# A change to a kernel

A Trainium2 kernel in Tile. Each change is traced through the code before it is run; then its result is given, and at the end why.

## The inputs

From the reference program:

~~~python
D_MODEL = 1024
BATCH = 1
SEQ = 256
DEPTH = 2
F32 = jnp.float32
CTX_LEN = 256
GRID_W = 64
N_EVEN = (DEPTH + 1) // 2
N_ODD = DEPTH // 2
N_MOD = 6
NORM_EPS = 1e-6
ML_HEADS = 4
ML_DH = 128
ML_W = ML_HEADS * ML_DH
ML_CHUNK = 64
AT_HEADS = 8
AT_KV = 2
AT_G = AT_HEADS // AT_KV
AT_DH = 64
AT_W = AT_HEADS * AT_DH
AT_KVW = AT_KV * AT_DH
Q_BLOCK = 128
ROPE_THETA = 10000.0
ROPE_NF = AT_DH // 4
EV_SPLITS = (ML_W, 2 * ML_W, 3 * ML_W, 4 * ML_W, 4 * ML_W + 4 * ML_HEADS,
             4 * ML_W + 4 * ML_HEADS + AT_W, 4 * ML_W + 4 * ML_HEADS + AT_W + AT_KVW)
EV_IN = 4 * ML_W + 4 * ML_HEADS + AT_W + 2 * AT_KVW
EV_MIX = ML_W + AT_W
S5_W = 512
S5_GSIZE = 16
S5_GROUPS = S5_W // S5_GSIZE
S5_N = 64
S5_CHUNK = 128
SSD_HEADS = 8
SSD_P = 64
SSD_W = SSD_HEADS * SSD_P
SSD_G = 2
SSD_N = 128
SSD_CONV = 3
SSD_CHUNK = 128
SSD_CONV_CH = SSD_W + 2 * SSD_G * SSD_N
OD_SPLITS = (S5_W, S5_W + SSD_W, S5_W + SSD_W + SSD_CONV_CH)
OD_MIX = S5_W + SSD_W
MOE_GROUPS = 4
~~~

The reference program's inputs, by name, type and shape:

~~~text
x: float32 [1, 256, 1024]
c: float32 [1, 1024]
ctx: float32 [1, 256, 1024]
c_ctx: float32 [1024]
ada_w: float32 [2, 1024, 6144]
ada_b: float32 [2, 6144]
norm_mix: float32 [2, 1024]
norm_ffn: float32 [2, 1024]
ev_w_in: float32 [1, 1024, 2832]
ev_w_out: float32 [1, 1024, 1024]
ml_gate_b: float32 [1, 16]
ml_norm: float32 [1, 512]
at_q_norm: float32 [1, 64]
at_k_norm: float32 [1, 64]
od_w_in: float32 [1, 1024, 2064]
od_w_out: float32 [1, 1024, 1024]
s5_a_re: float32 [1, 2, 32, 64]
s5_a_im: float32 [1, 2, 32, 64]
s5_log_dt: float32 [1, 2, 32]
s5_b_re: float32 [1, 2, 32, 64, 16]
s5_b_im: float32 [1, 2, 32, 64, 16]
s5_c_re: float32 [1, 2, 32, 16, 64]
s5_c_im: float32 [1, 2, 32, 16, 64]
s5_d: float32 [1, 512]
s5_glu_w: float32 [1, 512, 512]
s5_glu_b: float32 [1, 512]
ssd_conv_w: float32 [1, 3, 1024]
ssd_conv_b: float32 [1, 1024]
ssd_dt_bias: float32 [1, 2, 8]
ssd_a_log: float32 [1, 2, 8]
ssd_d: float32 [1, 8]
ssd_norm: float32 [1, 512]
moe_gr_w: float32 [2, 1024, 4]
moe_gr_b: float32 [2, 4]
moe_er_w: float32 [2, 1024, 16]
moe_er_b: float32 [2, 16]
moe_w_gate: float32 [2, 16, 1024, 512]
moe_w_up: float32 [2, 16, 1024, 512]
moe_w_down: float32 [2, 16, 512, 1024]
~~~

## The kernel

This version passes the check below. Parts that the changes do not touch are left out, as marked.

~~~python
import math
from itertools import chain, cycle
from contextlib import ExitStack, contextmanager
import concourse.bass as bass
import concourse.tile as tile
from concourse import mybir
from concourse._compat import with_exitstack
from concourse.bass import ds
F32 = mybir.dt.float32
F32R = mybir.dt.float32r
BF = mybir.dt.bfloat16
I32 = mybir.dt.int32
U32 = mybir.dt.uint32
AF = mybir.ActivationFunctionType
ALU = mybir.AluOpType
AX = mybir.AxisListType
PSUM = bass.MemoryType.PSUM
DRAM = bass.MemoryType.DRAM
D = 1024
KD = 8
T = 512
NT = 4
EPS = 1e-6
NEG = -1.0e30
class Net:
    def __init__(self, ctx, tc, a):
        self.tc, self.nc, self.a = tc, tc.nc, a
        self.ao, self.lastH = [], {}
        self.n, self.shsc, self.md, self.mcol, self.bgw, self.pools = 0, {}, {}, {}, iter(()), []
        ctx.enter_context(tc.manual_schedule(engines={mybir.EngineType.SP}))
        self.const = ctx.enter_context(tc.tile_pool(name="const", bufs=1))
        self.dr = ctx.enter_context(tc.tile_pool(name="dr", bufs=1, space=DRAM))
    @contextmanager
    def sub(self, name, **sb):
        with self.tc.tile_pool(name=name, bufs=1, reuse_waits="tile") as p:
            self.pools.append((p, sb))
            yield
            self.pools.pop()
    @contextmanager
    def phase(self, name, ps, **sb):
        with self.tc.tile_pool(name=name + "s", bufs=2, reuse_waits="tile") as self.sm, self.sub(name, **sb), \
                self.tc.tile_pool(name=name + "p", bufs=1, space=PSUM, reuse_waits="tile") as self.pp:
            self.npb = ps
            yield
    def nm(self, s):
        self.n += 1
        return f"{s}_{self.n}"
    def t(self, tag, shape, dt=F32):
        p, sb = next(x for x in reversed(self.pools) if tag in x[1])
        if isinstance(sb[tag], str):
            return self.t(sb[tag], shape, dt)
        if not isinstance(sb[tag], int):
            return self.t(next(sb[tag]), shape, dt)
        return p.tile(list(shape), dt, name=self.nm(tag), tag=tag, bufs=sb[tag])
    def skip(self, tag, n):
        for _ in range(n):
            self.t(tag, [128, 1])
    def ps(self, shape=(128, 512), tag="ps", dt=F32):
        if isinstance(self.npb[tag], str):
            tag = self.npb[tag]
        return self.pp.tile(list(shape), dt, name=self.nm("ps"), tag=tag, bufs=self.npb[tag])
    def split(self, hi, lo, src, eng=None):
        self.nc.scalar.copy(hi, src)
        (eng or self.nc.vector).tensor_sub(lo, src, hi.bitcast(F32))
    def mm3(self, p, x, y, first, last):
        mm = self.nc.tensor.matmul
        mm(p, x[0], y[0], start=first, stop=False)
        mm(p, x[0], y[1], start=False, stop=False)
        return mm(p, x[1], y[0], start=False, stop=last)
    def rsqrt(self, out, v, scale=1.0):
        nc, shape = self.nc, list(v.shape)
        i0 = self.sm.tile(shape, I32, name=self.nm("rq"), tag="rqi")
        i1 = self.sm.tile(shape, I32, name=self.nm("rq"), tag="rqj")
        nc.vector.tensor_scalar(i0, v.bitcast(I32), 1, None, op0=ALU.logical_shift_right)
        nc.vector.tensor_scalar(i1, i0, -1.0, float(0x5F3759DF), op0=ALU.mult, op1=ALU.add)
        z, f = i1.bitcast(F32), 1.0
        for it in range(3):
            t = self.sm.tile(shape, F32, name=self.nm("rq"), tag="rqt")
            nc.vector.scalar_tensor_tensor(t, z, 1.0 / (f * f), z, op0=ALU.mult, op1=ALU.mult)
            nc.vector.tensor_mul(t, t, v)
            zn = self.sm.tile(shape, F32, name=self.nm("rq"), tag="rqz")
            nc.vector.scalar_tensor_tensor(zn, t, 3.0, z, op0=ALU.subtract, op1=ALU.mult)
            z, f = zn, f * -2.0
        self.lastR = nc.vector.tensor_scalar(out, z, scale / f, None, op0=ALU.mult)
    def setup(self):
        nc, c = self.nc, self.const
        self.cT = c.tile([128, KD, 32], F32, name="cT")
        craw = c.tile([128, 2, KD], F32, name="craw")
        nc.sync.dma_start(craw[:, 0, :], self.a["c_ctx"].rearrange("(p k) -> p k", k=KD))
        nc.sync.dma_start(craw[:, 1, :], self.a["c"].rearrange("b (p k) -> p (b k)", k=KD))
        jp = self.jp = c.tile([128, 128], F32, name="jp")
        nc.gpsimd.iota(jp, pattern=[[1, 128]], base=0, channel_multiplier=-1,
                       allow_small_or_imprecise_dtypes=True)
        self.ident = c.tile([128, 128], F32, name="ident")
# ... lines 95 to 98 left out
    def load_x(self):
        self.xs = [self.const.tile([128, 2, D], F32, name=self.nm("x"), tag="x", bufs=2) for _ in range(2)]
        return [self.nc.sync.dma_start(self.xs[g], self.a[nm][0].rearrange("(i p) f -> p i f", p=128))
                for g, nm in enumerate(("ctx", "x"))]
    def x(self, i):
        return self.xs[i // 2][:, i % 2, :]
# ... lines 105 to 121 left out
    def ada_a(self, l):
        nc = self.nc
        cols = self.sm.tile([128, 3, KD], F32, name=self.nm("acol"), tag="acol", bufs=1)
# ... lines 125 to 139 left out
        sh = self.const.tile([128, 2, KD], F32, name=self.nm("sh"), tag="shc", bufs=2)
        sc = self.const.tile([128, 2, KD], F32, name=self.nm("sc"), tag="scc", bufs=2)
# ... lines 142 to 149 left out
    def ada_b(self, l):
        nc = self.nc
        self.mcol[l] = self.const.tile([128, 2, 2, KD], F32, name=self.nm("mcol"), tag="mcol", bufs=2)
        md = self.md[l] = self.dr.tile([2, 4096], F32, name=self.nm("mod"))
# ... lines 154 to 175 left out
    def bg(self, n=1000):
        for _ in range(n):
            with self.tc.high_priority():
                if next(self.bgw, self) is self:
                    break
    def after(self, ins, *deps):
        for d in deps:
            self.tc.add_manual_dep(ins.ins, d.ins.name, mybir.DependencyInfo(mybir.DependencyClass.NoSync, mybir.DependencyReason.DATA),
                                   reason="slots")
    def bcast(self, md, r, v, *hold):
        t = self.t("s4", [128, D])
        ap = md[r:r + 1, v * D:(v + 1) * D]
        self.after(self.nc.gpsimd.dma_start(t, ap.to_broadcast([128, D])), *hold)
        return t
    def rstd(self, tiles, ps):
        nc = self.nc
        n = len(tiles)
        ss = self.sm.tile([128, 2, n], F32, name=self.nm("ss"), tag="ss")
# ... lines 194 to 196 left out
        v = self.sm.tile([128, n], F32, name=self.nm("vv"), tag="vv")
        self.firstR = nc.vector.tensor_add(v, ss[:, 0], ss[:, 1])
        nc.vector.tensor_scalar(v, v, 1.0 / D, EPS, op0=ALU.mult, op1=ALU.add)
        r = self.const.tile([128, n], F32, name=self.nm("rstd"), tag="rstd", bufs=2)
# ... lines 201 to 228 left out
    def order(self, ops):
        for a, b in zip(ops, ops[1:]):
            self.after(b, a)
    def h1_tiles(self):
        return [[self.t("hT", [128, 4, T], F32R) for _ in range(2)] for _ in range(2)]
    def h1T(self, out, xT, sh, sc, chunked=False, hold=()):
        nc, (hi, lo) = self.nc, out
        for k in range(KD):
            for g in range(2):
                x, h, l = ((z[k // 4][:, k % 4, :].rearrange("q (s c) -> q s c", s=8)[:, :, 32 * g:32 * g + 32] if chunked else
                            z[k // 4][:, k % 4, 256 * g:256 * g + 256]) for z in (xT, hi, lo))
                nc.scalar.activation(h, x, AF.Identity, bias=sh[:, g, k:k + 1], scale=sc[:, g, k:k + 1])
                self.after(nc.vector.tensor_scalar(x, x, sc[:, g, k:k + 1], sh[:, g, k:k + 1], op0=ALU.mult, op1=ALU.add), *hold[k:k + 1])
                self.lastH[k % 2] = (nc.gpsimd if k % 2 else nc.vector).tensor_sub(l, x, h.bitcast(F32))
        return out
    def hk(self, hT, k, c):
        return [h[k // 4][:, k % 4, c] for h in hT]
ML_H = 4
def e_pieces(d, sb):
    if d == 0:
        return [(0, sb, 4)]
    return [[(1, 0, 1), (None, 2, 4)], [(0, 0, 4)], [(1, 2, 3)], [(0, 2, 4)]][sb]
def pairs(d, tb):
    if d == 0:
        return list(range(tb + 1))
    return [[0, 1], [1], [0, 1, 2, 3], [0, 1, 3]][tb]
class Even(Net):
# ... lines 256 to 280 left out
    def in_w(self, src, c0, c1, eng=None, lo="wl", hold=()):
        src, n = src.rearrange("(p k) f -> p k f", k=KD), c1 - c0
        return self.split_w([(lambda w, k=k: [(w, src[:, k:k + 4, c0:c1])]) for k in (0, 4)], n, ("wh", lo), eng, hold)
    def split_w(self, loads, n, tags, eng=None, hold=()):
        hi, lo = (self.t(t, [128, KD, n], F32R) for t in tags)
        for h, f in enumerate(loads):
            w = self.t("w", [128, 4, n])
            for o, i in f(w):
                self.nc.sync.dma_start(o, i)
            k = slice(4 * h, 4 * h + 4)
            self.ao.append(self.nc.scalar.copy(hi[:, k], w))
            self.after(self.ao[-1], *hold)
            (eng or self.nc.vector).tensor_sub(lo[:, k], w, hi[:, k].bitcast(F32))
        return hi, lo
    def nat(self, p, hT, w, i):
        for k in range(KD):
            self.mm3(p, self.hk(hT, k, slice(i * 128, i * 128 + 128)), [z[:, k, :] for z in w], k == 0, k == KD - 1)
    def tra(self, p, hT, w, c0, t0=0):
        for k in range(KD):
            self.mm3(p, [z[:, k, c0:c0 + 128] for z in w], self.hk(hT, k, slice(t0, T)), k == 0, k == KD - 1)
    def attn_prep(self, ax, i, qT, kT, va):
        nc = self.nc
        ss = self.sm.tile([128, 10], F32, name=self.nm("qss"), tag="qss")
# ... lines 304 to 307 left out
        v = self.sm.tile([128, 10], F32, name=self.nm("qv"), tag="qv")
        nc.vector.tensor_scalar(v, ss, 1.0 / 64, EPS, op0=ALU.mult, op1=ALU.add)
        rs = self.sm.tile([128, 10], F32, name=self.nm("qrs"), tag="qrs")
# ... lines 311 to 343 left out
    def attn(self, qT, kT, va, mixA):
        nc = self.nc
        for i in range(NT):
            nk = 2 if i < 2 else 4
            po = self.ps(tag="o")
            for g in range(4):
                pt = self.t("s4", [128, 2, 4, 128])
                for kv in range(2):
# ... lines 352 to 354 left out
                    mx = self.sm.tile([128, 4], F32, name=self.nm("mx"), tag="mx", bufs=4)
# ... lines 356 to 375 left out
    def gate_cols(self, ax, i, gp):
        o = gp[:, i, :].rearrange("p (y d h) -> p y d h", y=2, d=2)[:, :, :, 0:4]
        self.nc.vector.tensor_add(o, ax[:, 0:16].rearrange("p (d y h) -> p y d h", d=2, y=2),
                                  self.gateb.rearrange("p (d y h) -> p y d h", d=2, y=2))
    def ml_gates(self, gp):
# ... lines 381 to 393 left out
        F = f
        def scan(o, in0, op0, in1, op1):
            nc.vector.tensor_tensor_scan(o[0:4, :], in0[0:4, :], in1[0:4, :], 0.0, op0=op0, op1=op1)
            r = slice(32, 36)
            nc.vector.tensor_tensor_scan(o[r, 0:256][:, ::-1], in0[r, 0:256][:, ::-1], in1[r, 0:256][:, ::-1], 0.0, op0=op0, op1=op1)
            nc.vector.tensor_tensor_scan(o[r, 256:512][:, ::-1], in0[r, 256:512][:, ::-1], in1[r, 256:512][:, ::-1],
                                         o[r, 0:1], op0=op0, op1=op1)
# ... lines 401 to 411 left out
        cols = self.sm.tile([128, 2, NT, 2, 4], F32, name="gcol", bufs=1)
# ... lines 413 to 417 left out
    def mlstm(self, cols, nM, qT, kT, v1, hh):
        nc = self.nc
        ss = self.sm.tile([128, NT, ML_H], F32, name="mss", bufs=1)
        scr = self.t("scr", [128, 128])
        for h in range(ML_H):
            W = []
            for d in range(2):
# ... lines 425 to 428 left out
                w = self.const.tile([128, 1280], F32, name=self.nm("mW"), tag="x", bufs=2) if h % 2 == 0 else self.t("wh", [128, 1280])
# ... lines 430 to 454 left out
            for tb in range(4):
# ... lines 456 to 462 left out
                den = self.sm.tile([128, 3, 2], F32, name=self.nm("den"), tag="den", bufs=4)
# ... lines 464 to 471 left out
        def fin(mixM):
            v = self.sm.tile([128, NT, ML_H], F32, name="mv", bufs=1)
            nc.vector.tensor_scalar(v, ss, 1.0 / 128, EPS, op0=ALU.mult, op1=ALU.add)
            r = self.sm.tile([128, NT, ML_H], F32, name="mr", bufs=1)
            self.rsqrt(r, v)
            for tb in range(4):
                p = self.ps(tag="b")
                for h in range(ML_H):
                    nc.vector.tensor_scalar(hh[:, tb, h, :], hh[:, tb, h, :], r[:, tb, h:h + 1], None, op0=ALU.mult)
                    nc.tensor.transpose(p[:, h * 128:(h + 1) * 128], hh[:, tb, h, :], self.ident)
                self.split(mixM[0][:, :, tb * 128:(tb + 1) * 128], mixM[1][:, :, tb * 128:(tb + 1) * 128],
                           p.rearrange("p (h t) -> p h t", h=4))
        return fin
    def even(self, hT, bg):
        nc, src = self.nc, self.a["ev_w_in"][0]
        bg = iter(bg)
        qTa, kv = (self.const.tile([128, n, T], F32, name=self.nm("x"), tag="x", bufs=2) for n in (4, 2))
# ... lines 489 to 510 left out
        self.yd = self.dr.tile([2 * T, D], F32, name="yd")
# ... lines 512 to 563 left out
        def mm(p, i, c4):
            for k in range(KD):
                o = self.mm3(p, self.hk(mix, k, slice(i * 128, i * 128 + 128)), [z[:, k, :] for z in ws[c4]], k == 0, k == KD - 1)
            return o
        self.out_proj(mm, 0, range(NT), (self.lastP,))
    def out_proj(self, mm, l, tiles, hold):
# ... lines 570 to 575 left out
        for j, i in enumerate(tiles):
            r = 0 if i < 2 else 1
            ss = self.sm.tile([128, 4], F32, name=self.nm("ss"), tag="ss")
# ... lines 579 to 591 left out
    def layer0(self):
        with self.phase("E", dict(ps=2, a=2, b=2, o=1, d=1), wh=2, wl=2), self.sub("Eh", hT=4), \
                self.sub("E1", s2=6, s4=4, scr=1), self.sub("Em", m8=4), self.sub("Ea", mA=2), \
                self.sub("E2", w=5, og=4, nM=2, ab=1, ag=1, gateb=1, idr=1, kp=1, mk=1, rt=1):
            self.even_consts()
            first = self.ada_a(0)
# ... lines 598 to 608 left out
EVEN_BG = (4, 4, 6, 6, 6, 6, 6, 6, 6, 6, 6)
# ... lines 610 to 623 left out
NE = 16
TAIL = "S0a S0b M0a A0a Ga S1a S1b M1a A1a S2a Gb P0a P1a S2b P0b P1b S3a S3b R0 X0 X1 A2a P2a P2b A3a P3a P3b"
BESIDE = (1, 1, 1, 1, 1, 1, 2, 2, 3, 3, 4, 4, 6, 5, 0, 0)
class Moe(Even):
    def moe_consts(self):
        nc, c = self.nc, self.const
        self.tri = c.tile([128, 128], BF, name="tri")
        nc.vector.tensor_scalar(self.tri, self.jp, 0.0, None, op0=ALU.is_gt)
        self.ones = c.tile([128, 128], BF, name="ones")
        nc.gpsimd.memset(self.ones, 1.0)
        self.slot = c.tile([128, 96], F32, name="slot")
        nc.gpsimd.iota(self.slot, pattern=[[1, 96]], base=1, channel_multiplier=0, allow_small_or_imprecise_dtypes=True)
        self.pcol = c.tile([128, 2], F32, name="pcol")
        nc.gpsimd.iota(self.pcol, pattern=[[1, 2]], base=1, channel_multiplier=2, allow_small_or_imprecise_dtypes=True)
        self.irow = c.tile([128, 4, 16], F32, name="irow")
        nc.gpsimd.iota(self.irow, pattern=[[256, 4], [0, 16]], base=0, channel_multiplier=0, allow_small_or_imprecise_dtypes=True)
        self.w4 = c.tile([128, 4], F32, name="w4")
        nc.gpsimd.iota(self.w4, pattern=[[-1, 4]], base=4, channel_multiplier=0, allow_small_or_imprecise_dtypes=True)
    def first_max(self, v, nt, n):
        nc, s = self.nc, [128, nt, n, 4]
        m = self.sm.tile(s[:3], F32, name=self.nm("fm"), tag="fm")
        nc.vector.tensor_reduce(m, v, axis=AX.X, op=ALU.max)
        k = self.sm.tile(s, F32, name=self.nm("fk"), tag="fk", bufs=1)
        nc.vector.tensor_tensor(k, v, m[:, :, :, None].to_broadcast(s), op=ALU.is_equal)
        nc.vector.tensor_mul(k, k, self.w4[:, None, None, :].to_broadcast(s))
        km = self.sm.tile(s[:3], F32, name=self.nm("fn"), tag="fn", bufs=1)
        nc.vector.tensor_reduce(km, k, axis=AX.X, op=ALU.max)
        oh = self.sm.tile(s, F32, name=self.nm("foh"), tag="foh")
        nc.vector.tensor_tensor(oh, k, km[:, :, :, None].to_broadcast(s), op=ALU.is_equal)
        return oh, m
    def moe_prep(self, l, nt, conds, hold):
        nc = self.nc
        if l == 0:
            self.h2d = self.dr.tile([nt * 128, D], F32, name=self.nm("h2d"))
        else:
            self.hN = self.const.tile([128, nt, D], F32, name=self.nm("x"), tag="x", bufs=2)
        rw = self.sm.tile([128, KD, 20], F32, name=self.nm("rw"), tag="rw", bufs=1)
        nc.sync.dma_start(rw[:, :, 0:4], self.a["moe_gr_w"][l].rearrange("(k p) e -> p k e", k=KD))
        nc.sync.dma_start(rw[:, :, 4:20], self.a["moe_er_w"][l].rearrange("(k p) e -> p k e", k=KD))
        rb = self.sm.tile([128, 20], F32, name=self.nm("rb"), tag="rb", bufs=1)
# ... lines 664 to 667 left out
        for c in conds[::-1]:
            self.rwA[c] = self.sm.tile([128, KD, 20], F32, name=self.nm("rwA"), tag=f"rwA{c}", bufs=1)
# ... lines 670 to 673 left out
            self.rcst[c] = self.sm.tile([128, 20], F32, name=self.nm("rcst"), tag=f"rcst{c}", bufs=1)
# ... lines 675 to 679 left out
        self.lg = self.const.tile([128, nt, 20], F32, name=self.nm("lg"), tag="lg", bufs=1)
    def moe_norm(self, l, j, i, chunk, ss, last):
# ... lines 682 to 688 left out
        xT = self.t("s2", [128, 2, 128])
# ... lines 690 to 696 left out
        if chunk == 0:
            self.h = self.t("s4", [128, D]) if l == 0 else self.hN[:, j, :]
        h = self.h
        if last:
# ... lines 701 to 703 left out
        v = self.sm.tile([128, 2], F32, name=self.nm("vv"), tag="vv")
        nc.vector.tensor_reduce(v[:, 0:1], ss, axis=AX.X, op=ALU.add)
        nc.vector.tensor_scalar(v[:, 1:2], v[:, 0:1], 1.0 / D, EPS, op0=ALU.mult, op1=ALU.add)
        r = self.sm.tile([128, 1], F32, name=self.nm("rstd"), tag="rstd1")
# ... lines 708 to 718 left out
    def route(self, lg, nt):
# ... lines 720 to 723 left out
        e2 = sm.tile([128, nt, 4, 4], F32, name=self.nm("e2"), tag="e2", bufs=1)
# ... lines 725 to 728 left out
        for oh in (oh1[:, :, 1:5], oh2):
            o = sm.tile([128, nt, 16], F32, name=self.nm("OH"), tag="OH")
            nc.vector.tensor_mul(o.rearrange("p n (g i) -> p n g i", g=4), bc(ohg[:, :, :, None], 128, nt, 4, 4), oh)
            OH.append(o)
        sel = sm.tile([128, nt, 16], BF, name=self.nm("sel"), tag="sel")
# ... lines 734 to 740 left out
        self.R1 = sm.tile([128, nt, 16], F32, name=self.nm("R1"), tag="R1", bufs=1)
        nc.vector.scalar_tensor_tensor(self.R1, pr_[:, 0:nt, :], 1.0, sel, op0=ALU.add, op1=ALU.mult)
        cm = sm.tile([128, 2], F32, name=self.nm("cm"), tag="cm")
        nc.vector.tensor_reduce(cm[:, 0:1], pr_[:, nt, :], axis=AX.X, op=ALU.max)
        ci = sm.tile([128, 1], I32, name=self.nm("ci"), tag="ci", bufs=1)
        nc.vector.tensor_copy(ci, cm[:, 0:1])
        ge = sm.tile([128, nt, 4], F32, name=self.nm("ge"), tag="ge", bufs=1)
        nc.vector.tensor_sub(ge, v[:, :, 0], bc(m1[:, :, 0, None], 128, nt, 4))
        nc.scalar.activation(ge, ge, AF.Exp)
        gs = sm.tile([128, 2, nt], F32, name=self.nm("gs"), tag="gs", bufs=1)
        nc.vector.tensor_reduce(gs[:, 0, :], ge, axis=AX.X, op=ALU.add)
        w = self.const.tile([128, 2, nt], F32, name=self.nm("wj"), tag="wj", bufs=1)
        eg = sm.tile([128, nt, 4], F32, name=self.nm("eg"), tag="eg", bufs=1)
# ... lines 754 to 756 left out
        ex = sm.tile([128, nt], F32, name=self.nm("ex"), tag="ex", bufs=1)
# ... lines 758 to 762 left out
    def ranks(self, nt, V=True):
        nc, sm = self.nc, self.sm
        self.V, self.rank = [], []
        for j in range(2):
            t = sm.tile([128, nt, 16], F32, name=self.nm("rt"), tag="rtmp")
            nc.vector.tensor_mul(t, self.OH[j], self.R1)
            rk = sm.tile([128, nt], F32, name=self.nm("rk"), tag="rk")
            nc.vector.tensor_reduce(rk, t, axis=AX.X, op=ALU.add)
            self.rank.append(rk)
            if V:
                v = sm.tile([128, nt, 2, 16], BF, name=self.nm("V"), tag="V")
# ... lines 774 to 776 left out
    def slots(self, nt, C, rnd, tag=""):
        nc, sm = self.nc, self.sm
        p = self.ps([C, 16], "tr")
        for j in range(2):
            for i in range(nt):
                o = sm.tile([128, C], BF, name=self.nm("oh"), tag="ohs", bufs=3)
# ... lines 783 to 785 left out
        gi = sm.tile([C, 2, 16], I32, name=self.nm("gi"), tag="gi" + tag, bufs=1)
        nc.vector.tensor_scalar(gi[:, 0, :], p, 1.0, 0.0, op0=ALU.subtract, op1=ALU.max)
        nc.vector.tensor_scalar(gi[:, 1, :], gi[:, 0, :], 1, None, op0=ALU.logical_shift_right)
        f = sm.tile([C, 2, 16], F32, name=self.nm("ixf"), tag="ixf")
# ... lines 790 to 792 left out
        si = sm.tile([128, 2, 16], I32, name=self.nm("si"), tag="si" + tag, bufs=1)
# ... lines 794 to 797 left out
    def expert_gu(self, l, e, eng=None):
        nc, a = self.nc, self.a
        eng, self.lastD = iter(eng or [nc.sync] * 4), []
        gu = [[self.t("w", [128, 4, 512]) for _ in range(2)] for _ in range(2)]
        for h in range(2):
            for t, nm in zip(gu, ("moe_w_gate", "moe_w_up")):
                self.lastD.append(next(eng).dma_start(t[h], a[nm][l, ds(e, 1)].rearrange("o (p h k) f -> p (o h) k f", h=2, k=4)[:, h]))
        return (lambda k: gu[0][k // 4][:, k % 4, :], lambda k: gu[1][k // 4][:, k % 4, :])
    def expert_d(self, l, e, eng=None):
        nc, a = self.nc, self.a
        wd = [self.t("w", [128, 2, D]) for _ in range(2)]
        for h in range(2):
            self.lastD.append((eng or nc.sync).dma_start(wd[h], a["moe_w_down"][l, ds(e, 1)].rearrange("o (h p k) f -> (o h) p k f", h=2, k=2)[h]))
        return (lambda h, k: wd[h][:, k, :],)
    def expert_w(self, l, e, gu=None, d=None):
        return self.expert_gu(l, e, gu) + self.expert_d(l, e, d)
# ... lines 814 to 819 left out
        xT = self.t("xT", [128, KD, C])
# ... lines 821 to 829 left out
    def expert_up(self, xT, ws, C, tag="s2", ps="gu"):
        nc = self.nc
        wg, wu, _ = ws
        P = self.ps(tag=ps)
        Q = self.ps([128, 256], ps) if C > 64 else None
# ... lines 835 to 848 left out
    def expert_down(self, act, ws, si, C):
        nc, wd = self.nc, ws[2]
        tr = self.ps([128, 384], "tr")
        n1 = 384 if C > 64 else 256
# ... lines 853 to 859 left out
        O = self.ps(tag="o")
        O2 = self.ps([128, 256], "o") if C > 64 else None
        for n in range(4):
            h, kk = divmod(n, 2)
            for j in range(4):
                hf, b = divmod(j, 2)
                nc.tensor.matmul(O[32 * j:32 * j + 32, :], aT[:, n * 64 + 32 * b:n * 64 + 32 * b + 32], wd(h, kk)[:, hf * 512:hf * 512 + 512],
                                 start=(n == 0), stop=(n == 3))
            o = 256 + kk * 64 + 32 * h
            for c in range(4 if C > 64 else 0):
                nc.tensor.matmul(O2[32 * c:32 * c + 32, :], aT[:, o:o + 32], wd(h, kk)[:, c * 256:c * 256 + 256],
                                 start=(n == 0), stop=(n == 3))
        y = self.t("y2", [128, 512])
# ... lines 873 to 878 left out
    def scatter(self, y, idx, n):
        rows = self.yd.rearrange("t (c f) -> (t c) f", f=n)
        st = self.nc.gpsimd.indirect_dma_start(out=rows, out_offset=bass.IndirectOffsetOnAxis(ap=idx, axis=0), in_=y, in_offset=None,
                                               bounds_check=rows.shape[0] - 1, oob_is_err=False)
        for o in self.scats:
            self.tc.declare_no_dep(st.ins, o.ins, reason="rows of other slots")
        self.scats.append(st)
    def overflow(self, l, tiles, C, ci, g=None):
# ... lines 887 to 890 left out
        with self.tc.If(cnt > C):
            self.to_dram(l, nt)
            gt = self.dr.tile([NE, R, C], I32, name=self.nm("gt"))
            st = self.dr.tile([NE, R, 128, nb], I32, name=self.nm("st"))
# ... lines 895 to 899 left out
            with self.tc.For_i(0, NE) as e:
                ws = self.expert_w(l, e)
                gi = self.sm.tile([C, R], I32, name=self.nm("ogi"), tag="ogi", bufs=1)
                nc.gpsimd.dma_start(gi, gt[ds(e, 1)].rearrange("o r c -> c (o r)"))
                si = self.sm.tile([128, R, nb], I32, name=self.nm("osi"), tag="osi", bufs=1)
# ... lines 905 to 911 left out
    def to_dram(self, l, nt):
        nc = self.nc
        self.yd = self.dr.tile([2 * nt * 128, D], F32, name=self.nm("yd"))
        z = self.t("xg", [128, D])
        nc.gpsimd.memset(z, 0.0)
        if l:
            self.ranks(nt)
            self.h2d = self.dr.tile([nt * 128, D], F32, name=self.nm("h2d"))
        for j in range(nt):
            if l:
                nc.sync.dma_start(self.h2d[j * 128:(j + 1) * 128, :], self.hN[:, j, :])
            for k in range(2):
                nc.sync.dma_start(self.yd[j * 256 + 128 * k:j * 256 + 128 * k + 128, :], z)
    def last_rows(self, nt, C):
        nc, e = self.nc, NE - 1
        w = self.sm.tile([128, 2, nt], F32, name=self.nm("wl"), tag="wl", bufs=1)
# ... lines 928 to 930 left out
        S = self.t("s2", [128, 512])
# ... lines 932 to 939 left out
        sc = self.sm.tile([C, 1], F32, name=self.nm("wls"), tag="wls", bufs=1)
        nc.vector.tensor_copy(sc, pw)
        return dst, sc
    def last_down(self, act, wd, C):
# ... lines 944 to 953 left out
        for hf in range(2):
            O = self.ps([C, 512], "o")
            for n in range(4):
                nc.tensor.matmul(O, aT[:, n, :], wd(*divmod(n, 2))[:, 512 * hf:512 * hf + 512], start=(n == 0), stop=(n == 3))
            yield O
    def moe0(self):
        with self.phase("M0", dict(x=1, gu=4, tr=1, o=2, ps="gu"), xg=3, xT=2, s2=4, aT=2, y2=2, y1=2, raw=1, dst="raw", cy="xsT"), \
                self.sub("M0b", wb=5), self.sub("M0a", wa=5, w=chain(["wa"] * 5 + ["v"] * 4, cycle(["wb"] * 5 + ["wa"] * 5))):
            nc, nt, C, l, beside = self.nc, NT, 96, 0, self.odd_tables()
            ws = {0: self.expert_w(l, 0)}
# ... lines 964 to 999 left out
            for j in range(nt):
                self.load_y([ys[j][:, k] for k in range(2)], j)
            halves = [slice(512 * hf, 512 * hf + 512) for hf in range(2)]
            self.vo = vo = {}
            def pre(i):
                y, w = ys[i], self.wj[:, :, i:i + 1]
                nc.scalar.activation(y[:, 0], y[:, 0], AF.Copy, scale=w[:, 0])
                for h, f in zip("ab", halves):
                    z, x = y[:, 0, f], self.x(i)[:, f]
                    vo[f"S{i}{h}"] = nc.vector.scalar_tensor_tensor(z, y[:, 1, f], w[:, 1], z, op0=ALU.mult, op1=ALU.add)
                    vo[f"M{i}{h}"] = (nc.gpsimd if h == "b" or i > 1 else nc.vector).tensor_mul(z, z, g[:, i // 2, f])
                    vo[f"A{i}{h}"] = (nc.gpsimd if h == "b" else nc.vector).tensor_add(x, x, z)
            def post(i, h):
                f, p = halves["ab".index(h)], self.ps(tag="gu")
                x = self.x(i)[:, f]
                nc.tensor.matmul(p, dst[:, i * 128:(i + 1) * 128], yg[:C, i // 2, f], start=True, stop=True)
                vo[f"P{i}{h}"] = nc.vector.tensor_add(x, x, p)
# ... lines 1017 to 1036 left out
    def gate(self, l, r):
        return self.md[l][r:r + 1, 3 * D:4 * D].to_broadcast([128, D])
    def load_y(self, y, j):
        for k in range(2):
            self.nc.sync.dma_start(y[k], self.yd[j * 256:(j + 1) * 256, :].rearrange("(p j) f -> p j f", j=2)[:, k])
    def combine(self, tiles, l, g=None):
        nc, w = self.nc, self.wj
        for j, i in enumerate(tiles):
            y = [self.t("xg", [128, D]) for _ in range(2)]
            self.load_y(y, j)
            r = 0 if i < 2 else 1
            nc.scalar.activation(y[0], y[0], AF.Copy, scale=w[:, 0, j:j + 1])
            nc.vector.scalar_tensor_tensor(y[0], y[1], w[:, 1, j:j + 1], y[0], op0=ALU.mult, op1=ALU.add)
            if g is None:
                nc.sync.dma_start(y[1], self.gate(l, r))
            nc.gpsimd.tensor_mul(y[0], y[0], g[r] if g else y[1])
            nc.vector.tensor_add(self.x(i), self.x(i), y[0])
    def slot_cols(self, nt, w):
# ... lines 1055 to 1057 left out
        for j in range(2):
            for i in range(nt):
                o = sm.tile([128, 2, 64], F32, name=self.nm("oh"), tag="ohc")
                nc.vector.tensor_scalar(o, self.slot[:, None, 0:64].to_broadcast([128, 2, 64]), self.rank[j][:, i:i + 1], None, op0=ALU.is_equal)
                v = sm.tile([128, 2, 16], F32, name=self.nm("vc"), tag="vc")
# ... lines 1063 to 1065 left out
        sc = sm.tile([128, 2, 16], F32, name=self.nm("scol"), tag="scol", bufs=1)
        nc.vector.tensor_copy(sc, p)
        return sc
    def pick(self, e0, nt):
        nc = self.nc
        S = []
# ... lines 1072 to 1076 left out
        xT = self.t("xT", [128, KD, 256])
# ... lines 1078 to 1087 left out
                                             start=(kk == 0 and j == 0 and z == 0), stop=(kk == 1 and j == 1 and z == 1))
                if 1 in js:
                    o = xT[:, 2 * kp:2 * kp + 2, :]
                    if kp % 2:
                        nc.scalar.copy(o, p)
                    else:
                        nc.vector.tensor_copy(o, p)
        return [xT[:, :, 64 * i:64 * i + 64] for i in range(4)]
    def expert_tr(self, act):
        nc = self.nc
        tr = self.ps([128, 256], "o")
        for n in range(4):
            h, kk = divmod(n, 2)
            self.after(nc.tensor.transpose(tr[:, n * 64:n * 64 + 64], act[0][:, h * 256 + kk:(h + 1) * 256:2], self.ident[0:64, 0:64]), self.up)
        aT = self.t("aT", [128, 256])
        nc.vector.tensor_copy(aT, tr)
        return aT
    def expert_out(self, aT, ws, e, sc):
        nc, wd = self.nc, ws[2]
        dst = self.t("D", [128, 256], F32R)
        nc.vector.tensor_scalar(dst, self.trow, sc[:, 0, e:e + 1], None, op0=ALU.is_equal)
        O = self.ps(tag="o")
        for n in range(4):
            h, kk = divmod(n, 2)
            for j in range(4):
                hf, b = divmod(j, 2)
                nc.tensor.matmul(O[32 * j:32 * j + 32, :], aT[:, n * 64 + 32 * b:n * 64 + 32 * b + 32], wd(h, kk)[:, hf * 512:hf * 512 + 512],
                                 start=(n == 0), stop=(n == 3))
        y = [self.t(t, [128, 512], F32R) for t in ("yh", "yl")]
        nc.scalar.activation(y[0], O, AF.Copy, scale=sc[:, 1, e:e + 1])
        nc.vector.scalar_tensor_tensor(y[1], O, sc[:, 1, e:e + 1], y[0].bitcast(F32), op0=ALU.mult, op1=ALU.subtract)
        return y, dst
    def expert_sum(self, r, acc, first, last):
        y, dst = r
        for j in range(len(acc)):
            for z in range(2):
                for hf in range(2):
                    h = slice(64 * hf, 64 * hf + 64)
                    self.nc.tensor.matmul(acc[j][hf], dst[h, j * 128:(j + 1) * 128], y[z][h, :], start=(first and z == 0), stop=(last and z == 1))
    def moe1(self, out):
        nc, nt, C = self.nc, 2, 64
        self.yd = None
        with self.phase("M1", dict(gu=2, x=1, o=1, acc=4, tr="o"), wb=2), self.sub("M1h", hs=2), self.sub("M1e", we=2), \
                self.sub("M1d", xT=2, S=2, s2=3, aT=2, yh=2, yl=2, D=2, tr=1, y2="yh", xg="w", cy="w"), self.sub("M1w", wd=2), \
                self.sub("M1a", wa=6), self.sub("M1c", wc=4, w=cycle(["wc"] * 4 + ["wa"] * 6 + ["wb"] * 2 + ["we"] * 2 + ["wd"] * 2)):
            with self.tc.high_priority(offset=2000):
                ws = {0: self.expert_gu(1, 0, [nc.gpsimd] * 4)}
                ws[1] = self.expert_gu(1, 1)
                ws[0] += self.expert_d(1, 0)
            self.trow = self.t("tr", [128, 256])
            nc.gpsimd.iota(self.trow, pattern=[[1, 256]], base=1, channel_multiplier=0, allow_small_or_imprecise_dtypes=True)
            self.tok1 = self.sm.tile([128, 2], F32, name="tok1", bufs=1)
            nc.gpsimd.iota(self.tok1, pattern=[[128, 2]], base=1, channel_multiplier=1, allow_small_or_imprecise_dtypes=True)
            self.hs = [self.t("hs", [128, nt, D], F32R) for _ in range(2)]
            for j in range(nt):
                for f in (slice(0, 512), slice(512, 1024)):
                    nc.scalar.copy(self.hs[0][:, j, f], self.hN[:, j, f])
                    nc.gpsimd.tensor_sub(self.hs[1][:, j, f], self.hN[:, j, f], self.hs[0][:, j, f].bitcast(F32))
            self.wj, ci = self.route(self.lg, nt)
            xT = self.pick(0, nt)
            sc = self.slot_cols(nt, self.wj)
            acc = [[self.ps(tag="acc") for _ in range(2)] for _ in range(nt)]
            act, res = None, []
            for e in range(NE + 2):
                if e < NE:
                    if e % 4 == 2 and e + 2 < NE:
                        xT += self.pick(e + 2, nt)
                    if 0 < e < NE - 2:
                        ws[e + 1] = self.expert_gu(1, e + 1)
                    if e:
                        ws[e] += self.expert_d(1, e)
                    if e == NE - 2:
                        ws[e + 1] = self.expert_gu(1, e + 1)
                    if e == NE - 1:
                        g = self.t("w", [128, D])
                        nc.sync.dma_start(g, self.md[1][1:2, 3 * D:4 * D].to_broadcast([128, D]))
                prev = act
                if e < NE - 1:
                    act = self.expert_up(xT[e], ws[e], C)
                if 0 < e <= NE:
                    aT = self.expert_tr(prev)
                if e > 1:
                    self.expert_sum(res.pop(0), acc, e == 2, e == NE + 1)
                if 0 < e <= NE:
                    res.append(self.expert_out(aT, ws[e - 1], e - 1, sc))
                if e == NE - 1:
                    act = self.expert_up(xT[e], ws[e], C)
            self.overflow(1, (2, 3), C, ci, {1: g})
            for j in range(nt):
                for hf in range(2):
                    f = slice(512 * hf, 512 * hf + 512)
                    t = self.t("s2", [128, 512])
                    nc.vector.tensor_mul(t, acc[j][hf], g[:, f])
                    x = self.x(2 + j)[:, f]
                    (nc.gpsimd if hf else nc.vector).tensor_add(x, x, t)
                nc.sync.dma_start(out[j * 128:(j + 1) * 128, :], self.x(2 + j))
SH = 8
PI = math.pi
SEGS = 32
SCAN = 4
STEPS = "ISIIISSSIISIIIYSYSYYSYYYYYY"
class Odd(Moe):
    def sm_t(self, shape, tag, dt=F32, bufs=1):
        return self.sm.tile(list(shape), dt, name=self.nm(tag), tag=tag, bufs=bufs)
    def exp_acc(self, out, x):
        nc, sh = self.nc, list(x.shape)
        t = [self.sm_t(sh, f"ea{i}") for i in range(3)]
        ki = self.sm_t(sh, "eai", I32)
        nc.vector.tensor_scalar(t[0], x, -87.0, 87.0, op0=ALU.max, op1=ALU.min)
        nc.vector.tensor_scalar(t[1], t[0], 1.0 / math.log(2.0), 12582912.0, op0=ALU.mult, op1=ALU.add)
        nc.vector.tensor_scalar(t[1], t[1], 12582912.0, None, op0=ALU.subtract)
        nc.vector.scalar_tensor_tensor(t[0], t[1], -0.693359375, t[0], op0=ALU.mult, op1=ALU.add)
        nc.vector.scalar_tensor_tensor(t[0], t[1], 2.12194440e-4, t[0], op0=ALU.mult, op1=ALU.add)
        cs = [1.0 / math.factorial(i) for i in range(8)]
        nc.vector.tensor_scalar(t[2], t[0], cs[7], None, op0=ALU.mult)
        for i in range(6, 0, -1):
            nc.vector.scalar_tensor_tensor(t[2], t[2], cs[i], t[0], op0=ALU.add, op1=ALU.mult)
        nc.vector.tensor_scalar(t[1], t[1], 127.0, None, op0=ALU.add)
        nc.vector.tensor_copy(ki, t[1])
        nc.vector.tensor_scalar(ki, ki, 23, None, op0=ALU.logical_shift_left)
        nc.vector.scalar_tensor_tensor(out, t[2], 1.0, ki.bitcast(F32), op0=ALU.add, op1=ALU.mult)
    def log1p(self, out, e):
        nc, sh = self.nc, list(e.shape)
        z, z2, p = (self.sm_t(sh, f"lp{i}") for i in range(3))
        nc.vector.tensor_scalar(z, e, 2.0, None, op0=ALU.add)
        nc.vector.reciprocal(z2, z)
        nc.vector.tensor_mul(z, e, z2)
        nc.vector.tensor_mul(z2, z, z)
        nc.vector.tensor_scalar(p, z2, 2.0 / 17, None, op0=ALU.mult)
        for i in range(15, 1, -2):
            nc.vector.scalar_tensor_tensor(p, p, 2.0 / i, z2, op0=ALU.add, op1=ALU.mult)
        nc.vector.scalar_tensor_tensor(out, p, 2.0, z, op0=ALU.add, op1=ALU.mult)
    def sincos(self, s, c, th):
        nc, sh = self.nc, list(th.shape)
        k, r, q = (self.sm_t(sh, f"sc{i}") for i in range(3))
        nc.vector.tensor_scalar(k, th, 1.0 / (2 * PI), 12582912.0, op0=ALU.mult, op1=ALU.add)
        nc.vector.tensor_scalar(k, k, 12582912.0, None, op0=ALU.subtract)
        nc.vector.scalar_tensor_tensor(r, k, -6.28125, th, op0=ALU.mult, op1=ALU.add)
        nc.vector.scalar_tensor_tensor(r, k, -0.0019350051879882812, r, op0=ALU.mult, op1=ALU.add)
        nc.vector.scalar_tensor_tensor(r, k, -3.019915981956753e-07, r, op0=ALU.mult, op1=ALU.add)
# ... lines 1228 to 1234 left out
    def cmul(self, o, a, b, t, eng=None):
        e, t = eng or (self.nc.vector,) * 2, (t * 2)[:2] if isinstance(t, list) else [t, t]
        e[0].tensor_mul(o[0], a[0], b[0])
        e[0].tensor_mul(t[0], a[1], b[1])
        e[0].tensor_sub(o[0], o[0], t[0])
        e[1].tensor_mul(o[1], a[-1], b[0])
        e[1].tensor_mul(t[1], a[0], b[1])
        (e[1].tensor_sub if len(a) > 2 else e[1].tensor_add)(o[1], o[1], t[1])
    def odd_loads(self):
        a = self.a
        def ld(o, i):
            self.after(self.nc.gpsimd.dma_start(o, i), self.gathered)
# ... lines 1247 to 1261 left out
    def s5_params(self):
# ... lines 1263 to 1266 left out
        A = self.sm_t([128, 2, 32], "s5A", bufs=1)
# ... lines 1268 to 1319 left out
    def s5_v(self, d):
        V = [self.t("v", [128, 16, 8, 16]) for _ in range(2)]
        tmp = self.t("cy", [128, 16, 8, 16])
        pb = []
        for r in range(2):
            v = self.pw[:, 0:8, r, d * 16:(d + 1) * 16].rearrange("p e h -> p h e")
            if d == 0:
                v = v[:, :, ::-1]
            pb.append(v[:, :, :, None].to_broadcast([128, 16, 8, 16]))
        b = [self.bb[:, r, d * 16:(d + 1) * 16, None, :].to_broadcast([128, 16, 8, 16]) for r in range(2)]
        self.cmul(V, pb, b, tmp)
        return V
    def s5_min(self, V, tags):
        nc, mi = self.nc, []
        for r in range(2):
            m = self.t(tags[r], [128, 16, 128])
            for q in range(4):
                p = self.ps(tag="gu")
                for j in range(4):
                    nc.tensor.transpose(p[:, j * 128:(j + 1) * 128], V[r][:, 4 * q + j].rearrange("p s c -> p (s c)"), self.ident)
                nc.scalar.copy(m[:, 4 * q:4 * q + 4, :].rearrange("p h n -> p (h n)"), p)
                yield
            mi.append(m)
        self.mi.append(mi)
    def s5_c_loads(self, j):
        for q in range(4):
            src = self.a[("s5_c_re", "s5_c_im")[j]][0, q // 2].rearrange("(g h) c n -> (h c) g n", g=2)
            self.after(self.nc.gpsimd.dma_start(self.cr[:, j, q].rearrange("p (g n) -> p g n", g=2),
                                                src[(q % 2) * 128:(q % 2) * 128 + 128]), self.gathered)
    def s5_c(self, j):
        nc = self.nc
        p = self.ps([128, 4, 128], "tr")
        for q in range(4):
            self.after(nc.tensor.transpose(p[:, q, :], self.cr[:, j, q], self.ident), self.up)
        nc.scalar.mul(self.ct[:, j].rearrange("p d h c -> p (d h c)"), p.rearrange("p q f -> p (q f)"), (1.0, -1.0)[j])
# ... lines 1355 to 1368 left out
    def s5_cad(self):
        for o, i in self.cas:
            self.nc.sync.dma_start(o, i)
        self.cas = []
    def s5_intra(self, tb):
        nc, a = self.nc, self.a
        E = self.t("E", [128, 8, 240])
# ... lines 1376 to 1401 left out
    def s5_out(self, d, tag):
        ca = [self.t(tag, [128, 16, 8, 16]) for _ in range(2)]
        for r in range(2):
            self.nc.sync.dma_start(ca[r].rearrange("p h e c -> p (h e c)"), self.cad[2 * d + r])
        return ca
    def s5_skew(self):
        mt = [self.t(tag, [128, 4, 4, 128]) for tag in ("E", "LL")]
        for g in range(2):
            for s in range(8):
                self.nc.sync.dma_start(mt[g][16 * s:16 * s + 16], self.ed[:, 4 * g:4 * g + 4, :, (7 - s) * 16:(7 - s) * 16 + 128])
        return mt
    def od_w(self, c0):
        w = self.t("w", [128, KD, 128])
        self.nc.sync.dma_start(w, self.a["od_w_in"][0].rearrange("(p k) f -> p k f", k=KD)[:, :, c0:c0 + 128])
        hi, lo = (self.t(t, [128, KD, 128], F32R) for t in ("wh", "wl"))
        self.after(self.nc.scalar.copy(hi, w), self.lastU)
        self.nc.gpsimd.tensor_sub(lo, w, hi.bitcast(F32))
        return hi, lo
    def tok(self, hT, k, t0=0):
        return [h[k // 4][:, k % 4, :].rearrange("q (s c) -> q c s", s=8)[:, t0 // 8:, :] for h in hT]
    def trc(self, p, hT, w, t0=0):
        for k in range(KD):
            self.mm3(p, [z[:, k, :] for z in w], self.tok(hT, k, t0), k == 0, k == KD - 1)
    def u_w(self, hf):
        return self.in_w(self.a["od_w_in"][0], 256 * hf, 256 * hf + 256, self.nc.gpsimd, ("acsb", "wl")[hf])
    def s5_u(self, hT, w, beside):
        nc = self.nc
        u2 = [self.t(tag, [64, 16, 8, 16]) for tag in ("xsT", "nz")]
        U = self.const.tile([128, 32, 64], F32, name="U", tag="x", bufs=2)
        for hf in range(2):
            w = w if hf == 0 else self.u_w(1)
            for sp in range(4):
                p = self.ps([128, 256])
# ... lines 1435 to 1437 left out
                for j in range(2):
                    o = u2[hf][:, :, 2 * sp + j, :]
                    i = p[64 * j:64 * j + 64, :].rearrange("p (g c) -> p g c", c=16)
                    if j:
# ... lines 1442 to 1444 left out
            for q in range(2):
                p = self.ps([128, 8, 64], "b")
                for j in range(8):
                    nc.tensor.transpose(p[:, j, :], u2[hf][:, 8 * q + j].rearrange("p s c -> p (s c)"), self.ident[:64, :64])
                o = U[:, 16 * hf + 8 * q:16 * hf + 8 * q + 8, :]
                self.lastU = nc.scalar.copy(o, p) if q else nc.vector.tensor_copy(o, p)
        return U
# ... lines 1452 to 1469 left out
    def s5_scan(self, xs):
        nc, x = self.nc, xs.rearrange("p d r j h -> p (d r) j h")
        def step(l, a, b, n, tag):
            t = self.t(tag, [128, 2, 4, n, 16])
            for f in range(2) if n > 1 else (slice(0, 2),):
                i = a if n > 1 else a[:, None].to_broadcast([128, 2, 4, 1, 16])
                nc.vector.tensor_mul(t[:, f], i, self.lam[:, l, f, :, None, :].to_broadcast(list(i.shape)))
            tv = t[:, 1].rearrange("p (d r) n h -> p d r (n h)", d=2)
            o = t[:, 0].rearrange("p (d r) n h -> p d r (n h)", d=2)
            nc.vector.tensor_add(o, o, tv[:, :, ::-1])
            nc.vector.tensor_add(b, b, t[:, 0])
# ... lines 1481 to 1514 left out
    def s5_gelu(self):
# ... lines 1516 to 1521 left out
        gT = g2[:, 1].rearrange("p (q t k) -> p q t k", q=4, t=8)
        for hf in range(2):
            p = self.ps(tag="b")
            for t in range(4):
                nc.tensor.transpose(p[:, t * 128:(t + 1) * 128], gl[:, 4 * hf + t].rearrange("p g x c -> p (g x c)"), self.ident)
            o = gT[:, :, 4 * hf:4 * hf + 4, :].rearrange("p q t k -> p t q k")
            i = p.rearrange("p (t q k) -> p t q k", t=4, q=4)
            if hf:
                nc.scalar.copy(o, i)
            else:
# ... lines 1532 to 1547 left out
    def s5_glu(self, gT, w, mix):
        nc, (wp, bc) = self.nc, w
        for r in range(4):
            p = self.ps([128, 256])
            for q in range(4):
                nc.tensor.matmul(p, wp[:, q, r].rearrange("p x c -> p (x c)"), gT[:, q].rearrange("p t k -> p (t k)"), start=(q == 0), stop=(q == 3))
            s = self.t("s2", [128, 256])
            nc.scalar.activation(s, p, AF.Sigmoid, bias=bc[:, r:r + 1])
            nc.vector.tensor_mul(mix[:, r, :].rearrange("p (k t) -> p t k", t=8), s.rearrange("p (t k) -> p t k", t=8), gT[:, r])
# ... lines 1557 to 1585 left out
    def conv(self, hT, blk, out, t0=0):
        nc = self.nc
        n = T - t0
        p = self.ps([128, n])
        self.trc(p, hT, self.od_w(1024 + 128 * blk), t0)
        t = self.t("s2", [128, 512])[:, :n]
        nc.scalar.activation(t, p, AF.Identity, bias=self.cw[:, blk, 3:4], scale=self.cw[:, blk, 1:2])
        tv, pv = (z.rearrange("p (e t) -> p e t", t=256) for z in (t, p))
        nc.vector.scalar_tensor_tensor(tv[:, :, 1:256], pv[:, :, 0:255], self.cw[:, blk, 0:1], tv[:, :, 1:256], op0=ALU.mult, op1=ALU.add)
        nc.vector.scalar_tensor_tensor(tv[:, :, 0:255], pv[:, :, 1:256], self.cw[:, blk, 2:3], tv[:, :, 0:255], op0=ALU.mult, op1=ALU.add)
        nc.scalar.activation(out, t, AF.Silu)
    def ssd_dt(self, hT, R):
        nc = self.nc
        wr = self.sm_t([128, KD, 16], "wdr", bufs=1)
        nc.sync.dma_start(wr, self.a["od_w_in"][0].rearrange("(p k) f -> p k f", k=KD)[:, :, 2048:2064])
        wd = self.t("wh", [128, KD, 128], F32R)
        nc.gpsimd.memset(wd.bitcast(F32), 0.0)
        self.after(nc.scalar.copy(wd[:, :, 0:128], wd.bitcast(F32)), self.lastU)
        self.split(wd[:, :, 0:16], wd[:, :, 16:32], wr)
        p = self.ps()
        for k in range(KD):
            for z in range(2):
                nc.tensor.matmul(p, wd[:, k, :], self.tok(hT, k)[z], start=(k == 0 and z == 0), stop=(k == KD - 1 and z == 1))
        dr = self.t("s2", [32, 512])
        nc.vector.tensor_copy(dr, p[0:32, :])
# ... lines 1611 to 1646 left out
        ad = self.dr.tile([16, 256], F32, name=self.nm("acsd"))
# ... lines 1648 to 1651 left out
    def ssd_L(self, R):
        nc, LL = self.nc, self.t("LL", [128, 2, 8, 128])
        for i in range(2):
            L = []
# ... lines 1656 to 1665 left out
    def ssd_in(self, hT, R):
# ... lines 1667 to 1682 left out
        BT, CT = bct[:, 0:1024].rearrange("p (g t) -> p g t", g=2), bct[:, 1024:1536].rearrange("p (g t) -> p g t", g=2)
# ... lines 1684 to 1710 left out
    def ssd(self, R, mix):
        nc = self.nc
        xs, Bn, dt = R["xs"], R["B"], R["dt"]
        H = {}
# ... lines 1715 to 1739 left out
        for i in range(2):
# ... lines 1741 to 1744 left out
            L = R["ab"][i]
# ... lines 1746 to 1781 left out
    def odd_consts(self):
        nc = self.nc
        c = self.t("oc", [128, 5, 128])
        for j, (op, s) in enumerate(((ALU.is_ge, None), (ALU.is_le, None), (ALU.is_lt, NEG), (ALU.is_gt, NEG))):
            if s:
                nc.vector.tensor_scalar(c[:, j, :], self.jp, 0.0, s, op0=op, op1=ALU.mult)
            else:
                nc.vector.tensor_scalar(c[:, j, :], self.jp, 0.0, None, op0=op)
        nc.gpsimd.memset(c[:, 4, :], 1.0)
        self.tri0, self.tri1, self.drop0, self.drop1, self.onesf = (c[:, j, :] for j in range(5))
    def odd_tables(self):
# ... lines 1793 to 1814 left out
        self.cad = self.dr.tile([4, 128, 2048], F32, name="cad")
        self.ed = self.dr.tile([16, 8, 4, 240], F32, name="ed")
# ... lines 1817 to 1819 left out
    def layer1(self):
        nc = self.nc
        with self.phase("O", dict(ps=3, a=2, b=2, o=1), s2=5, s4=2, nz=1, scr=1, acsb=1, m8="nz"), \
                self.sub("O9", xs=1, oc=1, sct=2):
            for tag, n in (("s4", 2), ("nz", 1), ("acsb", 1)):
                self.skip(tag, n)
# ... lines 1826 to 1829 left out
            with self.sub("OA", hT=4, w=2, zT="s4"):
                with self.sub("O1", wh=2, wl=1):
# ... lines 1832 to 1844 left out
                    U = self.s5_u(hT, w, ca)
# ... lines 1846 to 1848 left out
                with self.sub("O2", wh=3, wl=3):
                    R = {}
# ... lines 1851 to 1857 left out
                    tb = [self.s5_out(0, "v")]
            with self.sub("OC", ca=2, wp=1, E=1, sk="s2"):
                tb.append(self.s5_out(1, "ca"))
                gw = self.glu_w()
# ... lines 1862 to 1869 left out
    def out_w1(self):
        nc, wo = self.nc, self.a["od_w_out"][0]
        ws = []
        for c in range(4):
            w, f = self.t("v", [128, KD, 256]), slice(256 * c, 256 * c + 256)
            for x in range(8):
                self.after(nc.sync.dma_start(w[16 * x:16 * x + 16, 0:4], wo[64 * x:64 * x + 64, f].rearrange("(q c) f -> c q f", q=4)), self.lastS)
            nc.sync.dma_start(w[:, 4:8], wo[512:1024, f].rearrange("(k p) f -> p k f", p=128))
            ws.append(w)
        return ws
    def out_proj1(self, mix, ws):
        def mm(p, i, c4):
            for k in range(KD):
                o = self.nc.tensor.matmul(p, mix[k // 4][:, k % 4, i * 128 - 256:i * 128 - 128], ws[c4][:, k, :], start=(k == 0), stop=(k == KD - 1))
            return o
        self.out_proj(mm, 1, (2, 3), (self.lastY,))
@with_exitstack
def trunk_kernel(ctx: ExitStack, tc: tile.TileContext, a, out):
    net = Odd(ctx, tc, a)
    net.setup()
    net.moe_consts()
    net.layer0()
    with net.sub("bg", bc=1, pw=1, lam=1, cw=1, aneg=1), net.sub("bv", v=4, LL=1, xsT=1):
        net.moe0()
        net.layer1()
    net.moe1(out[0])
_INS = ["x", "c", "ctx", "c_ctx", "ada_w", "ada_b", "norm_mix", "norm_ffn",
# ... lines 1897 to 1901 left out
def kernel(**inputs):
# ... lines 1903 to 1907 left out
    for name in _INS + ["rope"]:
        v = np.ascontiguousarray(rope_table() if name == "rope" else inputs[name])
        arrays[f"in_{name}_dram"] = v
        args[name] = nc.dram_tensor(f"in_{name}_dram", v.shape, mybir.dt.from_np(v.dtype), kind="ExternalInput").ap()
    out = nc.dram_tensor("out_0_dram", (1, 256, D), F32, kind="ExternalOutput").ap()
# ... lines 1913 to 1917 left out
~~~

## The check

Each version is built for the chip and then run in the instruction-level simulator with its race detector on. The run must end, and the outputs must be finite and agree with the reference within bounds. A version can fail by a data race, a semaphore race, a deadlock, NaN or inf, wrong values, a read of memory that it has not written, or a refusal by the build. The simulator fills memory that was never written with NaN and refuses most reads of bytes that still belong to an earlier tile. Tile gives a tile its slot at its first write; tiles of one tag take their slots in the order in which the code first writes them, while other ready work may be reordered; a deadlock over slots is found when the kernel is built.

## Change 1, to the kernel above

~~~diff
--- before.py
+++ after.py
@@ -46,6 +46,8 @@
         self.n += 1
         return f"{s}_{self.n}"
     def t(self, tag, shape, dt=F32):
+        if tag == "x":
+            return self.hN.rearrange("p a b -> p (a b)").rearrange("p (a b) -> p a b", a=shape[1])
         p, sb = next(x for x in reversed(self.pools) if tag in x[1])
         if isinstance(sb[tag], str):
             return self.t(sb[tag], shape, dt)
@@ -1129,7 +1131,7 @@
         self.yd = None
         with self.phase("M1", dict(gu=2, x=1, o=1, acc=4, tr="o"), wb=2), self.sub("M1h", hs=2), self.sub("M1e", we=2), \
                 self.sub("M1d", xT=2, S=2, s2=3, aT=2, yh=2, yl=2, D=2, tr=1, y2="yh", xg="w", cy="w"), self.sub("M1w", wd=2), \
-                self.sub("M1a", wa=6), self.sub("M1c", wc=4, w=cycle(["wc"] * 4 + ["wa"] * 6 + ["wb"] * 2 + ["we"] * 2 + ["wd"] * 2)):
+                self.sub("M1a", wa=6), self.sub("M1c", wc=4, w=cycle(["wc"] * 4 + ["wa"] * 6 + ["wb"] * 2 + ["we"] * 2 + ["wd"] * 2 + ["x"])):
             with self.tc.high_priority(offset=2000):
                 ws = {0: self.expert_gu(1, 0, [nc.gpsimd] * 4)}
                 ws[1] = self.expert_gu(1, 1)
@@ -1159,7 +1161,7 @@
                     if e == NE - 2:
                         ws[e + 1] = self.expert_gu(1, e + 1)
                     if e == NE - 1:
-                        g = self.t("w", [128, D])
+                        g = self.t("xT", [128, D])
                         nc.sync.dma_start(g, self.md[1][1:2, 3 * D:4 * D].to_broadcast([128, D]))
                 prev = act
                 if e < NE - 1:
~~~

### Trace

1. The hunks.
- Hunk 1: `t("x", shape)` returns a view of `self.hN` reshaped to `a=shape[1]`. No tile is allocated. It touches `hN` (const pool, tag "x", bufs=2, `[128, 2, 1024]` fp32).
- Hunk 2: the `w` cycle of "M1c" grows from 16 to 17 entries, and the last is "x".
- Hunk 3: `g` `[128, D]` takes tag "xT" (bufs=2, "M1d") and no longer takes a `w` entry.

2. Shapes of the view. `hN` holds 2048 fp32 per partition. `expert_gu` asks for `[128, 4, 512]`, so a=4 and b=512. `expert_d` asks for `[128, 2, D]`, so a=2 and b=1024. Both fit exactly and are legal SBUF DMA destinations and matmul operands.

3. Which `w` calls land on "x"? Call n does when n mod 17 = 16: n = 16, 33, 50, 67, 84, 101, 118.
- Prologue: gu0 0-3, gu1 4-7, d0 8-9.
- e=1: gu2 10-13, d1 14-15.
- Trip e (1 to 13) starts at 6e+4. e=2: gu3 16-19. e=13: gu14 82-85, d13 86-87.
- e=14: d14 88-89, gu15 90-93. e=15: d15 94-95.
- Call order in gu is gate h0, gate h1, up h0, up h1. So 16 is gu3 gate h0, 33 is d4 h1, 50 is d7 h0, 67 is gu11 up h1, and 84 is gu14 up h0.
- All five have the shapes of step 2.

4. Is `hN` overwritten before its readers are traced? The first overwrite is traced at e=2. The printed readers in `moe1` itself are `nc.scalar.copy(self.hs[0][:, j, f], self.hN[:, j, f])` and the GpSimd `tensor_sub`, both before the loop, so Tile tracks a write-after-read on one tile.
`pick(e + 2, nt)` runs at e=2, 6 and 10. At e=2 it precedes the gu3 load, but at 6 and 10 it follows overwrites. Its matmul operands are left out. The printed part has `z` in 0..1 in its start flag, which matches the two `hs` tiles.

5. Is each weight read before the next write into `hN`? With no new tile, program order decides which data a matmul sees.
- gu3 is loaded at e=2 and read by `expert_up(xT[3], ws[3])` at e=3. The next write is d4 at e=4.
- d4 is read by `expert_out(aT, ws[e - 1], ...)` at e=5. The next write is d7 at e=7.
- d7 is read at e=8. Call 67 is traced at e=10 (64-67).
- gu11 is read at e=11. Call 84 is traced at e=13 and read at e=14.
Every read precedes the following write.

6. The pooled tags. Sixteen slots remain, and reuse distance becomes 17 calls instead of 16. Removing `g` from the ring frees one entry. No slot is held longer relative to its successor.

7. `g` under "xT". Tiles in order: P0 (before the loop), P1 (e=2), P2 (e=6), P3 (e=10), then `g` (e=15). With two slots, `g` needs P2's, whose last reader is `expert_up(xT[11])` at e=11. P3 stays live through `expert_up(xT[15])` in the other slot. Size is 4 KiB against 8 KiB for `[128, KD, 256]`, so there is no growth. For its slot the DMA on SP waits only on e=11 work, which depends on earlier loads.

8. The overflow block, traced whatever `cnt` is. `g` is live across it: it is passed as `{1: g}` and read afterwards in `tensor_mul(t, acc[j][hf], g[:, f])`. Line 820 allocates `self.t("xT", [128, KD, C])` in `gather`, whose call from `overflow` is left out. `g` holds one slot. P3's is free after e=15, so gathered tiles rotate through one slot. That works if each is consumed by `expert_up` before the next is written. The round loop is left out, and so is how the builder hands out slots here.

9. `to_dram` reads `self.hN[:, j, :]` into `h2d`, and `hN` now holds gu14 weights. If `cnt > C` ran, values would be wrong. Each expert's count is out of 256 tokens with two picks over 16 experts, mean 32, against C=64. The actual count depends on data not printed, but exceeding twice the mean is not expected. The bytes read are written and belong to the same tile.

10. Ring calls inside overflow: `z` ("xg" maps to "w") is 96, and `expert_w` takes 97-102, so 101 is `wd` h0 `[128, 2, D]` on the view, a fitting shape. Later calls (`xg` per round, two per tile in `combine`, four in all) continue from 103. A 2-D `[128, D]` request at call 118 would receive `[128, 1024, 2]`. Reaching 118 needs 16 further calls, and the number of rounds R is left out. With R=3 or 4 and one gather each, the total stays near 110.

11. Weighing. The main path closes by steps 4, 5 and 7. The open risks: a build deadlock on "xT" with `g` held across the If, a shape refusal at call 118, and wrong values if overflow runs or `pick` reads `hN`. None is shown by the printed lines. The riskiest new access is the d4 load over gu3's bytes, closed by `expert_up(xT[e], ws[e], C)` at e=3 being traced before it. A pass is forecast.

Verdict before the run: it passes the check (chance of passing: 66 in 100).

### Result

The version deadlocked.

~~~text
DeadlockException: Deadlock detected!
Tile xT_2123_12437 (needed by I-12406, BassTileLoopBlock from kernel.py::902) is waiting for a slot of tag 'xT' of pool 'M1d' (bufs=2); only 1 of that tag's slots is held (by xT_2065_12156), but this control-flow block can't start until as many are free as its body uses.
If the tiles on a line above must be live at the same time, raise bufs= for their tag or give some of them another tag.
  line 1915, in kernel: with tile.TileContext(nc) as tc:
~~~

## Trying a fix

Step 8 lets the gathered tiles rotate through one "xT" slot. The message refuses that: the loop block, which needs xT_2123_12437, starts only when as many slots are free as its body uses. One of bufs=2 is held, by xT_2065_12156, so the body must need both. That holder is likely `g`: hunk 3 moves it to "xT", and it stays live from e=15 across `overflow` until the final `tensor_mul`. `g` needs a slot that the loop never asks for. Returning it to "w" would undo the hunk, and `xT=3` would add 8 KiB. "hs" has two 8 KiB slots, is requested nowhere else in print, and its tiles are likely last read by `pick` at e=10. No other printed tile that is live across the block has this fault.

~~~diff
--- before.py
+++ after.py
@@ -1162,5 +1162,5 @@
                         ws[e + 1] = self.expert_gu(1, e + 1)
                     if e == NE - 1:
-                        g = self.t("xT", [128, D])
+                        g = self.t("hs", [128, D])
                         nc.sync.dma_start(g, self.md[1][1:2, 3 * D:4 * D].to_broadcast([128, D]))
                 prev = act
~~~

Both "xT" slots should be free when the loop block starts, and the 4 KiB `g` adds no space in an 8 KiB "hs" slot. Its DMA waits only for the earlier picks. The new risk is a left-out line of `overflow` that still reads `self.hs[0]`. An older one remains: `to_dram` reads an overwritten `hN` if an expert exceeds 64 rows. Neither seems likely, so a pass is expected. Chance of passing: 82 in 100.

The patched version passed the check.

The run confirms that `g` under "hs" lets the loop block start; the patched version was not run on a chip. The patch cures the fault and keeps the change but for the tag in hunk 3: the view of `hN` stays in the ring and `g` stays out of it. `xT=3` is another place to try, but the printed lines do not show how many of three slots the body would use, nor whether the space is there. That "hs" is free rests on left-out lines, as the try says. "Its DMA waits only for the earlier picks" is too narrow: the GpSimd `tensor_sub` also reads `hs[0]`. The pass does not prove the overflow branch right.

## Why change 1 failed

The deciding rule comes from the message: a control-flow block "can't start until as many are free as its body uses". A tile with a reader after the block that depends on the block's work cannot give its slot up before it, and the wait then closes on itself. The last picked tile could not be the lasting holder, since `expert_up(xT[e], ws[e], C)` at e=15 comes before the block.

Before the change `g` came from the "w" ring, so no "xT" tile was live across the loop.

On a chip. The build stops while the instructions are being ordered, so no program exists and nothing reaches a chip.

The trace in hindsight. Step 8 reached the place and judged it by the wrong condition, though it noted that the builder's handling of slots there was not printed: "That works if each is consumed by `expert_up` before the next is written." It assumed that one free slot is enough for the loop block to start. The printed lines showed the squeeze: `xT=2`, `g` live across `overflow`, a `For_i` body with `gi` shaped `[C, R]`, which suggests several rounds, and the "xT" allocation that step 8 cites. Step 11 listed this deadlock first among the open risks, set it aside with "None is shown by the printed lines", and forecast a pass with it open; it also named the d4 load, which was safe, as the riskiest access.

Step 7's closure covers `g` getting a slot, not holding it. The patched version keeps the view of `hN` and builds, so the shape refusal feared in step 10 did not occur. Step 9's danger remains if `cnt > C`: `to_dram` would still read weights from `hN`, and the pass does not show that branch to be right.

To carry over. When a tile that a `tc.If` or `tc.For_i` block does not use is live across it, compare its tag's bufs minus the slots held by such tiles with the slots of that tag the block's body uses; the block starts only if they are enough.
